# A change to a kernel

A Trainium2 kernel in Tile for eight cores. Each change is traced through the code before it is run; then its result is given, and at the end why.

## The inputs

From the reference program:

~~~python
D_MODEL = 1024
BATCH = 1
SEQ = 512
DEPTH = 2
GRID_W = 64
CTX_LEN = 256
Q_BLOCK = 128
EPS = 1e-6
ROPE_THETA = 10000.0
DA_HEADS = 4
DA_QK_DIM = 64
DA_V_DIM = 2 * DA_QK_DIM
DA_WIDTH = DA_HEADS * DA_V_DIM
GQ_HEADS = 8
GQ_KV_HEADS = 2
GQ_GROUP = GQ_HEADS // GQ_KV_HEADS
GQ_DIM = 128
GQ_WIDTH = GQ_HEADS * GQ_DIM
HY_WIDTH = 512
HY_ORDER = 2
HY_SHORT = 3
HY_EMB = 33
HY_BANDS = (HY_EMB - 1) // 2
HY_FFN = 64
HY_TARGET = 1e-2
HY_FAST_PCT = 0.3
HY_SLOW_PCT = 1.5
HY_MAX_DECAY = math.log(HY_TARGET) / HY_FAST_PCT
HY_MIN_DECAY = math.log(HY_TARGET) / HY_SLOW_PCT
HY_U = (HY_ORDER + 1) * HY_WIDTH
D_MIX = DA_WIDTH + GQ_WIDTH + HY_WIDTH
COL_SIZES = (DA_HEADS * 2 * DA_QK_DIM, DA_HEADS * 2 * DA_QK_DIM, DA_WIDTH, DA_WIDTH,
             GQ_WIDTH, GQ_KV_HEADS * GQ_DIM, GQ_KV_HEADS * GQ_DIM, GQ_WIDTH,
             HY_U, HY_WIDTH)
D_IN = sum(COL_SIZES)
kernel_name = 'hymba_style_diffattn_gqa_hyena_dit'
~~~

The reference program's inputs, by name, type and shape, before any split over the cores:

~~~text
x: bfloat16 [1, 512, 1024]
c: bfloat16 [1, 1024]
ctx: bfloat16 [1, 256, 1024]
c_ctx: bfloat16 [1024]
ada_w: bfloat16 [2, 1024, 3072]
ada_b: bfloat16 [2, 3072]
norm_g: bfloat16 [2, 1024]
w_in: bfloat16 [2, 1024, 6656]
w_out: bfloat16 [2, 2048, 1024]
da_lambda: bfloat16 [2, 4, 64]
da_subln_g: bfloat16 [2, 128]
gq_q_g: bfloat16 [2, 128]
gq_k_g: bfloat16 [2, 128]
gq_out_g: bfloat16 [2, 1024]
hy_short_w: bfloat16 [2, 3, 1536]
hy_short_b: bfloat16 [2, 1536]
hy_w1: bfloat16 [2, 33, 64]
hy_b1: bfloat16 [2, 64]
hy_w2: bfloat16 [2, 64, 64]
hy_b2: bfloat16 [2, 64]
hy_w3: bfloat16 [2, 64, 64]
hy_b3: bfloat16 [2, 64]
hy_w4: bfloat16 [2, 64, 1024]
hy_freq: bfloat16 [2, 64]
hy_bias: bfloat16 [2, 512]
hy_out_g: bfloat16 [2, 512]
final_g: bfloat16 [1024]
~~~

## The kernel

This version passes the check below. Parts that the changes do not touch are left out, as marked.

~~~python
import math
import numpy as np
import concourse.bass as bass
import concourse.tile as tile
from concourse import mybir
dt = mybir.dt
F32, BF, F16, F32R = dt.float32, dt.bfloat16, dt.float16, dt.float32r
AF = mybir.ActivationFunctionType
ALU = mybir.AluOpType
AX = mybir.AxisListType
PSUM = bass.MemoryType.PSUM
EPS = 1e-6
# ... lines 13 to 15 left out
LX, LC = 512, 256
# ... lines 17 to 65 left out
def kernel(tc, ins, outs):
    nc = tc.nc
    V, S, T, G = nc.vector, nc.scalar, nc.tensor, nc.gpsimd
# ... lines 69 to 94 left out
    with ExitStack() as es:
        P1 = es.enter_context(tc.tile_pool(name="one", bufs=1))
        P2 = es.enter_context(tc.tile_pool(name="two", bufs=2))
# ... lines 98 to 100 left out
        def mm(shape=(128, 512), d=F32, name="mm"):
            return PM.tile(list(shape), d, tag="mm", name=name)
# ... lines 103 to 105 left out
        def staging(name, items):
# ... lines 107 to 110 left out
            t = P1.tile([n, 128], BF, name=name)
# ... lines 112 to 118 left out
        def ld(eng, name, n, src, c0=0, c1=128):
            g, r = R[name]
            eng.dma_start(out=stgs[g][0][r:r + n, c0:c1], in_=src)
        def col(name, i=0, n=1, p=slice(0, 128)):
            g, r = R[name]
            return stgs[g][2][p, r + i:r + i + n]
        idb = P1.tile([128, 128], BF, name="idb")
# ... lines 126 to 128 left out
        nc.sync.dma_start(out=idb[:], in_=d_idb[:, :])
        ld(nc.scalar, "norm_g", 16, ins["norm_g"][:, :].rearrange("l (j p) -> (l j) p", p=128))
        xin = [P1.tile([128, 2, 1024], BF, tag=t, name="xin_" + t) for t in ("hck", "PtG", "rd")]
        adw = [P1.tile([128, 8, 384], BF, tag="hxk", name="adw0")]
# ... lines 133 to 139 left out
        id16 = P1.tile([128, 128], F16, name="id16")
        nc.scalar.dma_start(out=id16[:], in_=d_id16[:, :])
        for nm, key in (("b1", "hy_b1"), ("b2", "hy_b2"), ("b3", "hy_b3"), ("fr", "hy_freq")):
            ld(nc.gpsimd, nm, 1, ins[key][:, :].rearrange("(o l) i -> o (l i)", o=1))
# ... lines 144 to 157 left out
        def const(name, val, d):
            t = P1.tile([128, 128], d, name=name)
            V.memset(f32(t[:]) if d == F32R else t[:], val)
            return t
        o128 = const("o128", 1.0 / 128, F32R)
        o1024 = const("o1024", 1.0 / 1024, F32R)
        s1024 = const("s1024", 1.0 / 1024, BF)
# ... lines 165 to 170 stand in the diff
            w = ins["w_in"][l].rearrange("(k p) c -> p k c", p=128)
            offs = {"kg": [grp * 128 + 3072], "qg": [pid * 128 + 2048], "gg": [pid * 128 + 3584],
                    "ka": [head * 128 + 512], "qa": [head * 128], "ga": [head * 128 + 1536],
                    "v": [grp * 128 + 3328, head * 128 + 1024],
                    "hA": [pid * 64 + 5120, pid * 64 + 4608], "hB": [pid * 64 + 5632, pid * 64 + 6144]}
            for nm in names:
                n = 256 if nm == "v" else 128
                t = P1.tile([128, 8, n], BF, tag="w_" + nm, name=f"w_{nm}{l}")
                W[nm, l] = t
                o = offs[nm]
# ... lines 181 to 183 left out
        def load_wout_a(l, after):
            w = ins["w_out"][l]
            a = P1.tile([128, 8, 1024], BF, tag="wo_a", name=f"wo_a{l}")
            V.tensor_copy(out=a[:, 0, 0:1], in_=after)
            dsy(out=a[:], in_=w[512:1536, :].rearrange("(k p) c -> p k c", p=128))
            W["wo", l] = (W["wo", l], a)
        def load_wout_b(l, after):
            w = ins["w_out"][l]
            b = P1.tile([128, 8, 1024], BF, tag="wo_b", name=f"wo_b{l}")
            W["wo", l] = b
            for t in (b[:, 0], b[:, 4]):
                V.tensor_copy(out=t[:, 0:1], in_=after)
            dsy(out=b[:, 0:4], in_=w[0:512, :].rearrange("(k p) c -> p k c", p=128))
            dsy(out=b[:, 4:8], in_=w[1536:2048, :].rearrange("(k p) c -> p k c", p=128))
# ... lines 198 to 200 left out
        w1b = P1.tile([33, 2, 64], BF, name="w1b")
        dsy(out=w1b[:], in_=ins["hy_w1"][:, :, :].rearrange("l i j -> i l j"))
        w2b = P1.tile([128, 64], BF, name="w2b")
        dsy(out=w2b[:], in_=ins["hy_w2"][:, :, :].rearrange("l i j -> (l i) j"))
        w3b = P1.tile([128, 64], BF, name="w3b")
        dsy(out=w3b[:], in_=ins["hy_w3"][:, :, :].rearrange("l i j -> (l i) j"))
        def to_cols(i):
            t, n, _ = stgs[i]
            pt = mm((128, 128), BF, "pt")
            T.transpose(pt[:, 0:n], t[:, :], idb[0:n, 0:n])
# ... lines 211 to 217 left out
        V.tensor_scalar(out=sth[:], in0=col("c", 0, 16), scalar1=-80.0, scalar2=None, op0=ALU.max)
        S.activation(sth[:], sth[:], AF.Exp, scale=-1.0)
        V.tensor_scalar(out=sth[:], in0=sth[:], scalar1=1.0, scalar2=None, op0=ALU.add)
        V.reciprocal(sth[:], sth[:])
        sil = P1.tile([128, 16], F32, name="sil")
        V.tensor_tensor(out=sil[:], in0=sth[:], in1=col("c", 0, 16), op=ALU.mult)
        silb = P1.tile([128, 2, 16], F16, name="silb")
        V.tensor_copy(out=silb[:, 0], in_=sil[:])
        V.tensor_tensor(out=silb[:, 1], in0=sil[:], in1=silb[:, 0], op=ALU.subtract)
        silv = silb[:, :, :].rearrange("p h (c k) -> p k h c", c=2)
        adall, av1 = {}, []
# ... lines 229 to 244 left out
            every = P1.tile([128, 8, F], F32, tag="yg" if l else "ade0", name=f"ade{l}")
# ... lines 246 to 263 left out
        load_win(0, ("gg", "ga", "hB", "hA"))
        w4b = P1.tile([128, 2, 64], BF, name="w4b")
# ... lines 266 to 268 left out
        skb = P1.tile([128, 2, 64], BF, name="skb")
        dsy(out=skb[:], in_=ins["hy_bias"][:, :].rearrange("(o l) c -> o l c", o=1).to_broadcast([128, 2, 64]))
        lamb = P1.tile([128, 8, 64], BF, tag="hl0", name="lamb")
        dsy(out=lamb[:], in_=ins["da_lambda"][:, :, :].rearrange("(o l) i c -> o (l i) c", o=1).to_broadcast([128, 8, 64]))
        hxk = P1.tile([128, 8, 512], F16, tag="hxk", name="hxk0")
        hck = P1.tile([128, 8, 256], F16, tag="hck", name="hck0")
        xn = {0: P1.tile([128, 2, 1024], F32R, tag="wo_b", name="xnc"), 1: P1.tile([128, 4, 1024], F32R, tag="wo_a", name="xnx")}
        for g, tiles in ((0, [(0, 0), (0, 1)]), (1, [(1, 0), (1, 1), (2, 0), (2, 1)])):
            nt = len(tiles)
            ss = P1.tile([128, nt], F32, name=f"ss{g}")
            for i, (a, b) in enumerate(tiles):
                jk = P1.tile([128, 1024], BF, tag="rsk" if i % 2 else "th", name="junk")
# ... lines 281 to 284 left out
            rs = P1.tile([128, nt], F32, name=f"rs0_{g}")
            S.activation(ss[:], ss[:], AF.Ln, scale=1.0 / 1024, bias=eps3[:, 0:1])
            last_exp = S.activation(rs[:], ss[:], AF.Exp, scale=-0.5)
            for i, (a, b) in enumerate(tiles):
                if g and i == 3:
                    S.activation(xn[g][:, i], xin[a][:, b], AF.Identity, scale=rs[:, i:i + 1])
                else:
                    V.tensor_scalar(out=xn[g][:, i], in0=xin[a][:, b], scalar1=rs[:, i:i + 1], scalar2=None, op0=ALU.mult)
        with tc.issue_after(last_exp.ins):
            S.preload_act_table_set("silu_and_others")
        pw = mm((128, 512), F32, "pw")
        for i in range(WARM):
            T.matmul(pw[:, 0:384], lhsT=idb[:], rhs=adw[0][:, i % 8, :], start=True, stop=True)
        def h0():
            A1, SH, _ = adall[0]
            for k in range(8):
                px = mm((128, 256), F32, "pxc")
                for t in range(2):
                    T.matmul(px[:, 128 * t:128 * t + 128], lhsT=xn[0][:, t, 128 * k:128 * k + 128], rhs=identr, start=True, stop=True)
                if k % 2:
                    V.tensor_scalar(out=hck[:, k], in0=px[:], scalar1=A1[:, k, 1:2], scalar2=SH[:, k, 1:2], op0=ALU.mult, op1=ALU.add)
                else:
                    S.activation(hck[:, k], px[:], AF.Identity, scale=A1[:, k, 1:2], bias=SH[:, k, 1:2])
                if k % 4 == 3:
                    yield
            for k in range(8):
                px = mm((128, 512), F32, "pxx")
                for t in range(4):
                    T.matmul(px[:, 128 * t:128 * t + 128], lhsT=xn[1][:, t, 128 * k:128 * k + 128], rhs=identr, start=True, stop=True)
                if k % 2:
                    V.tensor_scalar(out=hxk[:, k], in0=px[:], scalar1=A1[:, k, 0:1], scalar2=SH[:, k, 0:1], op0=ALU.mult, op1=ALU.add)
                else:
# ... lines 317 to 324 stand in the diff
        for l in range(2):
            li = 0.8 - 0.6 * math.exp(-0.3 * l)
            V.tensor_scalar(out=hg[:, 2 + l:3 + l], in0=col("sub_g", l), scalar1=0.5 * (1.0 - li), scalar2=None, op0=ALU.mult)
        V.tensor_scalar(out=hg[:, 4:6], in0=col("ho_g", 0, 2), scalar1=0.5, scalar2=None, op0=ALU.mult)
        def late_loads(pay):
            ftab = P1.tile([128, 5120], F16, tag="wo_a", name="ftab")
            G.tensor_copy(out=ftab[:, 0:1], in_=pay[:, 53:54])
# ... lines 332 to 343 left out
                dsy(out=xr[64:96, :], in_=ins["ctx"][0, bass.ds(pid * 32, 32), :])
            return ftab
        rg = P1.tile([128, 2, 512], F32, name="rg")
        rd = P1.tile([128, 2, 512], F32, tag="rd", name="rd")
        dx = P1.tile([128, 2, 4, 512], F16, name="dx")
        dc = P1.tile([128, 2, 2, 256], F16, name="dc")
# ... lines 350 to 356 stand in the diff
                t = P1.tile([128, 128], F32, tag=("snd_a", "rcv_a")[i], name=f"wbd{i}")
                G.memset(t[:], 0.0)
                for l in range(2):
                    V.tensor_copy(out=t[64 * l:64 * l + 64, 64 * l:64 * l + 64], in_=wb[64 * l:64 * l + 64, :])
                wbd.append(t)
            yield
# ... lines 363 to 365 left out
            for i in range(3):
                a = P1.tile([128, 96], F32, tag="ut256", name=f"mlp_a{i}")
                kk = P1.tile([128, 96], F32, tag="gA256", name=f"mlp_k{i}")
                p = mm((128, 96), F32, "pmlp")
                T.matmul(p[:], lhsT=(w1f if i == 0 else wbd[i - 1])[:], rhs=(zt if i == 0 else hin)[:], start=True, stop=True)
                S.activation(a[:], p[:], AF.Identity, scale=col("fr"), bias=bfr[:, i:i + 1])
                G.tensor_scalar(out=kk[:], in0=a[:], scalar1=1.0 / (2 * math.pi), scalar2=MAGIC, op0=ALU.mult, op1=ALU.add)
                G.tensor_scalar(out=kk[:], in0=kk[:], scalar1=MAGIC, scalar2=-2 * math.pi, op0=ALU.subtract, op1=ALU.mult)
                G.tensor_tensor(out=a[:], in0=a[:], in1=kk[:], op=ALU.add)
                G.tensor_scalar(out=a[:], in0=a[:], scalar1=3.1415925, scalar2=-3.1415925, op0=ALU.min, op1=ALU.max)
                if i < 2:
                    hin = P1.tile([128, 96], F32, tag="mlph", name=f"mlp_h{i}")
                    S.activation(hin[:], a[:], AF.Sin)
                    yield
                else:
                    S.activation(pay[:, 6:54].bitcast(F16), a[:], AF.Sin)
            FT.append(late_loads(pay))
            evp = ada(1, pay)
            h3 = P1.tile([128, 768], F16, name="h3")
            for b, e, o in ((0, 64, 0), (64, 96, 512)):
                V.tensor_copy(out=h3[:, o:o + 8 * (e - b)].rearrange("p (r f) -> p r f", r=8), in_=evp[:, :, 6:54].bitcast(F16)[:, :, b:e])
            H3.append(h3)
            yield
        EPL = {}
        ST = {}
        def mv(l, ctx, qhalf=False):
            f, nat = (HCM if ctx else HXM)[l]
            w = 16 if ctx else 32
            def get(k):
                a = f(k)
                return a[:, :, bass.ds(half * w, w)] if qhalf else a
            return get
        def proj(w, get, n, wide=False):
            p = (s2 if wide else mm)((128, 512), F32, "pj")
# ... lines 400 to 410 stand in the diff
            pr = slice(0, np_)
            taps = [col(wn, 3 * l + j, 1, pr) for j in range(3)]
            d = P1.tile([np_, n], F32, tag=f"c{nm}{n}", name=f"c{nm}")
            S.activation(d[:], p[pr, 0:n], AF.Identity, bias=col(bn, l, 1, pr), scale=taps[1])
# ... lines 415 to 439 stand in the diff
            e = P1.tile([128, 5], F32, name=f"epl{l}")
            V.scalar_tensor_tensor(out=e[:], in0=th[:, 0:5], scalar=0.0, in1=eps3[:], op0=ALU.mult, op1=ALU.add)
            EPL["e"] = e
        def rsq(dst, src, i=0, scale=1.0):
            e = EPL["e"]
            t = P1.tile([128, 512], F32, tag="lnt", name="lnt")
            n = int(np.prod(dst.shape[1:]))
            S.activation(t[:, 0:n], src, AF.Ln, bias=e[:, i:i + 1], scale=scale)
            S.activation(dst, t[:, 0:n], AF.Exp, scale=-0.5)
        def rope_to(qn, n, rot, cos, sin, dsts):
            pr_ = mm((128, 512), F32, "pr")
            T.matmul(pr_[:, 0:n], lhsT=rot, rhs=qn[:, 0:n], start=True, stop=True)
# ... lines 452 to 456 left out
            for d, sl in dsts:
                V.tensor_tensor(out=d, in0=t1[sl, 0:n], in1=t2[sl, 0:n], op=ALU.add)
        KV = {}
        def alloc_kv(l):
            KV[l] = (P2.tile([128, 768], F32R, tag="kgT", name=f"kgT{l}"),
                     P2.tile([128, 768], F32R, tag="kaT", name=f"kaT{l}"),
                     P2.tile([128, 6, 256], F16, tag="vsb", name=f"vsb{l}"))
        def keys_g(l, ctx):
            n = LC if ctx else LX
            b = 512 if ctx else 0
            kgT, kaT, vsb = KV[l]
            full = mv(l, ctx)
            p = proj(W["kg", l], full, n, not ctx)
            k0 = P1.tile([128, 512], F32, tag="k0", name="k0")
            S.activation(k0[:, 0:n], p[:, 0:n], AF.Identity, scale=col("k_g", l))
            sq = P2.tile([128, 512], F32R, tag="sqk", name="sqk")
            S.activation(sq[:, 0:n], p[:, 0:n], AF.Square)
            pm_ = mm((128, 512), F32, "pmk")
            T.matmul(pm_[:, 0:n], lhsT=o128[:], rhs=sq[:, 0:n], start=True, stop=True)
            rs = P1.tile([128, 512], F32, tag="rsk", name="rsk")
            rsq(rs[:, 0:n], pm_[:, 0:n])
            if ctx:
                V.tensor_tensor(out=kgT[:, b:b + n], in0=k0[:, 0:n], in1=rs[:, 0:n], op=ALU.mult)
            else:
                kn = P2.tile([128, 512], F32R, tag="qn", name="kn")
                V.tensor_tensor(out=kn[:], in0=k0[:], in1=rs[:], op=ALU.mult)
                rope_to(kn, n, rotg, rg[:, 0], rg[:, 1], [(kgT[:, 0:512], slice(0, 128))])
            yield
        def keys_a(l, ctx):
            n = LC if ctx else LX
            b = 512 if ctx else 0
            _, kaT, _ = KV[l]
            p = proj(W["ka", l], mv(l, ctx), n, not ctx)
            if ctx:
                S.copy(kaT[:, b:b + n], p[:, 0:n])
            else:
                kn = P2.tile([128, 512], F32R, tag="qn", name="kna")
                S.copy(kn[:], p[:])
                rope_to(kn, n, rotd, rd[:, 0], rd[:, 1], [(kaT[:, 0:512], slice(0, 128))])
            yield
        def values(l, ctx):
            n = LC if ctx else LX
            b = 512 if ctx else 0
            vsb = KV[l][2]
            nat = (HCM if ctx else HXM)[l][1]
# ... lines 502 to 508 stand in the diff
                    S.copy(vsb[:, b // 128 + t], p[:])
                yield
        q0 = P1.tile([128, 384], F32R, name="q0")
        q1 = P1.tile([128, 384], F32R, name="q1")
        G.memset(f32(q0[:]), 0.0)
        G.memset(f32(q1[:]), 0.0)
        def queries_g(l, ctx):
            n = LC if ctx else LX
            p = proj(W["qg", l], mv(l, ctx), n, not ctx)
            sq = P2.tile([128, 512], F32R, tag="sqk", name="sqq")
            S.activation(sq[:, 0:n], p[:, 0:n], AF.Square)
            pq = mm((128, 4, 2), F32, "pq")
            nt = n // 128
            for t in range(nt):
                T.matmul(pq[:, t], lhsT=sq[:, 128 * t:128 * t + 128], rhs=o128[:, 0:2], start=True, stop=True)
            sc = P2.tile([128, 4], F32, tag="sclq", name="sclq")
            rsq(sc[:, 0:nt], pq[:, 0:nt, 0], 1, 128.0)
            qT = P1.tile([128, n], F32R, tag="qgT" if not ctx else "qgc", name="qgT")
            if ctx:
                S.activation(qT[:], p[:, 0:n], AF.Identity, scale=col("q_g", l))
            else:
                qn = P2.tile([128, 512], F32R, tag="qn", name="qn")
                S.activation(qn[:], p[:], AF.Identity, scale=col("q_g", l))
                rope_to(qn, n, rotg, rg[:, 0], rg[:, 1], [(qT[:], slice(0, 128))])
            ST[l, ctx].update(qT=qT, sclq=sc)
            yield
        def queries_a(l, ctx):
            n = (LC if ctx else LX) // 2
            p = proj(W["qa", l], mv(l, ctx, True), n)
            if ctx:
                S.mul(q0[0:64, 256:384], p[0:64, 0:n], 0.125)
                S.mul(q1[64:128, 256:384], p[64:128, 0:n], 0.125)
            else:
                qn = P2.tile([128, 512], F32R, tag="qn", name="qna")
                S.mul(qn[:, 0:n], p[:, 0:n], 0.125)
                c, s = (rd[:, i].rearrange("p (r f) -> p r f", r=8)[:, :, bass.ds(half * 32, 32)] for i in range(2))
                rope_to(qn, n, rotd, c, s, [(q0[0:64, 0:256], slice(0, 64)), (q1[64:128, 0:256], slice(64, 128))])
            yield
        neglam = []
        def lambdas():
            lp = P1.tile([128, 2, 2, 64], F32, tag="th", name="lp")
            lv = lamb[:, :, :].rearrange("p (l i t) c -> p l i t c", l=2, i=2)
            V.tensor_tensor(out=lp[:], in0=lv[:, :, :, 0, :], in1=lv[:, :, :, 1, :], op=ALU.mult)
            ls = P1.tile([128, 4], F32, name="ls")
            V.reduce_sum(out=ls[:], in_=lp[:].rearrange("p l i c -> p (l i) c"), axis=AX.X)
            z = P1.tile([128, 1], F32, name="lz")
            V.tensor_scalar(out=z[:], in0=EPL["e"][:, 0:1], scalar1=0.0, scalar2=None, op0=ALU.mult)
            le = P1.tile([128, 4], F32, name="le")
            S.activation(le[:], ls[:], AF.Exp, bias=z[:])
            for l in range(2):
                li = 0.8 - 0.6 * math.exp(-0.3 * l)
                t = P1.tile([128, 1], F32, name=f"nlam{l}")
                V.tensor_tensor(out=t[:], in0=le[:, 2 * l + 1:2 * l + 2], in1=le[:, 2 * l:2 * l + 1], op=ALU.subtract)
                V.tensor_scalar(out=t[:], in0=t[:], scalar1=-li, scalar2=None, op0=ALU.add)
                neglam.append(t)
            yield
        HF = {}
        def make_filter(l, ctx):
# ... lines 567 to 579 left out
            sq = P2.tile([128, 4, 2, 64], F32R, tag="sqk", name="hfsq")
# ... lines 581 to 589 left out
            ad = P1.tile([128, 2, 4, 64], F16, tag="us", name="hfad")
# ... lines 591 to 604 left out
        def exchange(recv, send):
            with tc.collective(replica_groups=GROUPS, shared_outs=[recv], sems=1) as cc:
                inc = cc.remote_dma_broadcast_einops(recv, send, remote_sem=cc.sems[0], rearrange="R p S f -> S p R f")
                cc.wait_inc(cc.sems[0], inc, acquire=[recv])
            yield
# ... lines 610 to 621 left out
        def hyena(l, ctx, snd):
            st_ = ST[l, ctx]
            n, ut, cA, gH = st_["n"], st_["ut"], st_["cA"], st_["gH"]
# ... lines 625 to 631 left out
            us = P1.tile([128, 4, 64], F16, tag="us", name="us")
# ... lines 633 to 647 left out
            py = mm((128, 512), F32, "py")
# ... lines 649 to 654 left out
            sq = P2.tile([128, 512], F32R, tag="sqk", name="sqh")
            V.memset(f32(sq[0:64, 0:n]), 0.0)
            S.activation(sq[hi, 0:n], zh[hi, 0:n], AF.Square)
            pm_ = mm((128, 512), F32, "pmh")
# ... lines 659 to 692 left out
        def gq_attn(l, ctx, snd):
            st_ = ST[l, ctx]
            n, qT, sc = st_["n"], st_["qT"], st_["sclq"]
            kgT, _, vsb = KV[l]
            c0, c1 = (512, 768) if ctx else (0, 768)
            w = n // 8
            Pt = P1.tile([128, 2, 256] if ctx else [128, 6, 512], F16, tag="PtGc" if ctx else "PtG", name="PtG")
            for t in range(n // 128):
                P, m = softmax_rows(qT[:, 128 * t:128 * t + 128], kgT, c0, c1, sc[:, t:t + 1], "g")
                V.tensor_scalar(out=P[:, 0:c1 - c0], in0=P[:, 0:c1 - c0], scalar1=m[:, 3:4], scalar2=None, op0=ALU.mult)
                to_keys(P, Pt, t, c1 - c0)
                yield
            nj = (c1 - c0) // 128
            O = mm((128, 512), F32, "O")
            for j in range(nj):
                T.matmul(O[:, 0:n], lhsT=vsb[:, c0 // 128 + j, 0:128], rhs=Pt[:, j, 0:n], start=(j == 0), stop=(j == nj - 1))
            sq = P2.tile([128, 512], F32R, tag="sqk", name="sqg")
            S.activation(sq[:, 0:n], O[:, 0:n], AF.Square)
            V.scalar_tensor_tensor(out=snd[:, :, 0:w], in0=dv(O[:, 0:n]), scalar=hg[:, l:l + 1], in1=dv(st_["gG"][:]), op0=ALU.mult, op1=ALU.mult)
            pm_ = mm((128, 512), F32, "pmg")
            T.matmul(pm_[:, 0:n], lhsT=o128[:], rhs=sq[:, 0:n], start=True, stop=True)
            S.copy(snd[:, :, w:2 * w].bitcast(BF), dv(pm_[:, 0:n]))
            yield
        def da_attn(l, ctx, snd):
            st_ = ST[l, ctx]
            n = st_["n"] // 2
            _, kaT, vsb = KV[l]
            c0, c1 = (512, 768) if ctx else (0, 768)
            nk = c1 - c0
            b0 = 256 if ctx else 0
            Pt = P1.tile([128, 2, 128] if ctx else [128, 6, 256], F16, tag="PtDc" if ctx else "PtD", name="PtD")
            for t in range(n // 128):
                sl = slice(b0 + 128 * t, b0 + 128 * t + 128)
                Pa, ma = softmax_rows(q0[:, sl], kaT, c0, c1, None, "a")
                Pb, mb = softmax_rows(q1[:, sl], kaT, c0, c1, None, "b")
                V.tensor_tensor(out=mb[:, 1:2], in0=mb[:, 3:4], in1=neglam[l][:], op=ALU.mult)
                dg = P2.tile([128, 2, 128], F16, tag="dg", name="dg")
                V.tensor_scalar(out=dg[:, 0], in0=id16[:], scalar1=ma[:, 3:4], scalar2=None, op0=ALU.mult)
                V.tensor_scalar(out=dg[:, 1], in0=id16[:], scalar1=mb[:, 1:2], scalar2=None, op0=ALU.mult)
                for j0 in range(0, nk // 128, 3):
                    j1 = min(j0 + 3, nk // 128)
                    pT = mm((128, 3, 128), F32, "pTa")
                    for j in range(j0, j1):
                        T.matmul(pT[:, j - j0], lhsT=Pa[:, 128 * j:128 * j + 128], rhs=dg[:, 0], start=True, stop=False)
                        T.matmul(pT[:, j - j0], lhsT=Pb[:, 128 * j:128 * j + 128], rhs=dg[:, 1], start=False, stop=True)
                    S.copy(Pt[:, j0:j1, 128 * t:128 * t + 128], pT[:, 0:j1 - j0])
                yield
            nj = nk // 128
            O = mm((128, 512), F32, "Oa")
            for j in range(nj):
                T.matmul(O[:, 0:n], lhsT=vsb[:, c0 // 128 + j, 128:256], rhs=Pt[:, j, 0:n], start=(j == 0), stop=(j == nj - 1))
            sq = P2.tile([128, 512], F32R, tag="sqk", name="sqd")
            S.activation(sq[:, 0:n], O[:, 0:n], AF.Square)
            pm_ = mm((128, 512), F32, "pmd")
            T.matmul(pm_[:, 0:n], lhsT=o128[:], rhs=sq[:, 0:n], start=True, stop=True)
            rs = P1.tile([128, 512], F32, tag="rsk", name="rsd")
            rsq(rs[:, 0:n], pm_[:, 0:n])
            oa = P1.tile([128, 256], F32, tag="zh", name="oa")
# ... lines 751 to 798 stand in the diff
                js = slice(4 * jj, 4 * jj + 4)
                for j4 in range(4):
# ... lines 801 to 844 stand in the diff
                px = mm((128, 4, 96), BF, "px")
                for k in range(4):
                    T.transpose(px[:, k, :], xr[:, 128 * (4 * kk + k):128 * (4 * kk + k) + 128], idb[0:96, 0:96])
                V.tensor_copy(out=xT[:, 4 * kk:4 * kk + 4, :], in_=px[:])
            yield
        def call(f, *a):
            f(*a)
            yield
        def chain(*gens):
            for g in gens:
                yield from g
        def weave(*pairs):
            live = [[g, n] for g, n in pairs]
            while live:
                for it in list(live):
                    for _ in range(it[1]):
                        if next(it[0], live) is live:
                            live.remove(it)
                            break
# ... lines 864 to 909 stand in the diff
        nc.sync.dma_start(out=out[0].rearrange("(r p) c -> p r c", p=64), in_=ev[:])
~~~

## The check

Each version is built for the chip and then run in the instruction-level simulator with its race detector on. The run must end, and the outputs must be finite and agree with the reference within bounds. A version can fail by a data race, a semaphore race, a deadlock, NaN or inf, wrong values, a read of memory that it has not written, or a refusal by the build. The simulator fills memory that was never written with NaN and refuses most reads of bytes that still belong to an earlier tile. Tile gives a tile its slot at its first write; tiles of one tag take their slots in the order in which the code first writes them, while other ready work may be reordered; a deadlock over slots is found when the kernel is built.

## Change 1, to the kernel above

~~~diff
--- before.py
+++ after.py
@@ -165,6 +165,8 @@
         eps3 = P1.tile([128, 5], F32, name="eps3")
         for i, e in enumerate((EPS, EPS * 128, EPS / (HYS * HYS), EPS * LX * LX, EPS * LC * LC)):
             V.memset(eps3[:, i:i + 1], e)
+        one1 = P1.tile([128, 1], F32, name="one1")
+        V.memset(one1[:], 1.0)
         W = {}
         dsy = nc.sync.dma_start
         def load_win(l, names):
@@ -317,8 +319,8 @@
                     S.activation(hxk[:, k], px[:], AF.Identity, scale=A1[:, k, 0:1], bias=SH[:, k, 0:1])
                 if k % 4 == 3:
                     yield
-        HXM = {0: (lambda k: hxk[:, k, :].rearrange("p (r f) -> p r f", r=8), hxk)}
-        HCM = {0: (lambda k: hck[:, k, :].rearrange("p (r f) -> p r f", r=8), hck)}
+        HXM = {0: (lambda k: hxk[:, k, :].rearrange("p (r f) -> p r f", r=8), lambda k, t: hxk[:, k, 128 * t:128 * t + 128])}
+        HCM = {0: (lambda k: hck[:, k, :].rearrange("p (r f) -> p r f", r=8), lambda k, t: hck[:, k, 128 * t:128 * t + 128])}
         to_cols(1)
         hg = P1.tile([128, 6], F32, name="hg")
         V.tensor_scalar(out=hg[:, 0:2], in0=col("go_g", 0, 2), scalar1=0.5, scalar2=None, op0=ALU.mult)
@@ -350,7 +352,7 @@
         xr = P1.tile([96, 1024], BF, tag="hxt", name="xr")
         H3, FT = [], []
         def mlp():
-            w1f = P1.tile([33, 128], F32, tag="mh", name="w1f")
+            w1f = P1.tile([33, 128], F32, tag="mh64", name="w1f")
             V.tensor_copy(out=w1f[:], in_=w1b[:].rearrange("p l j -> p (l j)"))
             wbd = []
             for i, wb in enumerate((w2b, w3b)):
@@ -400,11 +402,17 @@
             for k in range(8):
                 T.matmul(p[:, 0:n], lhsT=w[:, k, :], rhs=get(k), start=(k == 0), stop=(k == 7))
             return p
-        def gate_of(p, n, tag, pr=slice(0, 128)):
+        def gate_of(l, p, n, tag, pr=slice(0, 128)):
             th = P1.tile([128, 512], F32, tag="th", name="th")
-            EPL["th"] = S.activation(th[pr, 0:n], p[pr, 0:n], AF.Tanh, scale=0.5)
             g = P1.tile([128, n], F16, tag=f"{tag}{n}", name=tag)
-            V.scalar_tensor_tensor(out=g[pr], in0=th[pr, 0:n], scalar=1.0, in1=p[pr, 0:n], op0=ALU.add, op1=ALU.mult)
+            if l == 0:
+                EPL["th"] = S.activation(th[pr, 0:n], p[pr, 0:n], AF.Tanh, scale=0.5)
+                V.scalar_tensor_tensor(out=g[pr], in0=th[pr, 0:n], scalar=1.0, in1=p[pr, 0:n], op0=ALU.add, op1=ALU.mult)
+            else:
+                S.activation(th[pr, 0:n], p[pr, 0:n], AF.Exp, scale=-1.0)
+                S.activation(th[pr, 0:n], th[pr, 0:n], AF.Ln, bias=one1[pr])
+                S.activation(th[pr, 0:n], th[pr, 0:n], AF.Exp, scale=-1.0)
+                V.scalar_tensor_tensor(out=g[pr], in0=th[pr, 0:n], scalar=2.0, in1=p[pr, 0:n], op0=ALU.mult, op1=ALU.mult)
             return g, th
         def short_conv(l, p, nm, np_, n, ctx):
             wn, bn = ("wA", "bA") if nm == "hA" else ("wB", "bB")
@@ -415,25 +423,28 @@
             V.scalar_tensor_tensor(out=d[:, 1:n], in0=p[pr, 0:n - 1], scalar=taps[0], in1=d[:, 1:n], op0=ALU.mult, op1=ALU.add)
             V.scalar_tensor_tensor(out=d[:, 0:n - 1], in0=p[pr, 1:n], scalar=taps[2], in1=d[:, 0:n - 1], op0=ALU.mult, op1=ALU.add)
             return d
-        def gates(l, ctx):
+        def gates_h(l, ctx):
             n = LC if ctx else LX
-            full, hq = mv(l, ctx), mv(l, ctx, True)
+            full = mv(l, ctx)
             p = proj(W["hA", l], full, n, True)
             cA = short_conv(l, p, "hA", 128, n, ctx)
             yield
             p = proj(W["hB", l], full, n, False)
-            gH, th = gate_of(p, n, "gH", slice(64, 128))
+            gH, th = gate_of(l, p, n, "gH", slice(64, 128))
             cB = short_conv(l, p, "hB", 64, n, ctx)
-            yield
-            p = proj(W["gg", l], full, n, True)
-            gG, th = gate_of(p, n, "gG")
-            yield
-            p = proj(W["ga", l], hq, n // 2)
-            gA, th = gate_of(p, n // 2, "gA")
-            yield
             ut = P1.tile([64, n], F16, tag=f"ut{n}", name="ut")
             G.tensor_tensor(out=ut[:], in0=cA[0:64, :], in1=cB[:], op=ALU.mult)
-            ST[l, ctx] = dict(gG=gG, gA=gA, gH=gH, cA=cA, ut=ut, n=n, th=th)
+            ST[l, ctx] = dict(gH=gH, cA=cA, ut=ut, n=n)
+            yield
+        def gates_o(l, ctx):
+            n = LC if ctx else LX
+            p = proj(W["gg", l], mv(l, ctx), n, True)
+            gG, th = gate_of(l, p, n, "gG")
+            yield
+            p = proj(W["ga", l], mv(l, ctx, True), n // 2)
+            gA, th = gate_of(l, p, n // 2, "gA")
+            ST[l, ctx].update(gG=gG, gA=gA, th=th)
+            yield
         def phase(l, th):
             with tc.issue_after(EPL["th"].ins):
                 S.preload_act_table_set(NLE)
@@ -502,7 +513,7 @@
             for t in range(n // 128):
                 p = mm((128, 256), F32, "pv")
                 for k in range(8):
-                    T.matmul(p[:], lhsT=nat[:, k, 128 * t:128 * t + 128], rhs=W["v", l][:, k, :], start=(k == 0), stop=(k == 7))
+                    T.matmul(p[:], lhsT=nat(k, t), rhs=W["v", l][:, k, :], start=(k == 0), stop=(k == 7))
                 if t % 2:
                     V.tensor_copy(out=vsb[:, b // 128 + t], in_=p[:])
                 else:
@@ -751,48 +762,47 @@
             V.scalar_tensor_tensor(out=oa[:, 0:n], in0=O[:, 0:n], scalar=hg[:, 2 + l:3 + l], in1=st_["gA"][:], op0=ALU.mult, op1=ALU.mult)
             V.tensor_tensor(out=snd, in0=dv(oa[:, 0:n]), in1=dv(rs[:, 0:n]), op=ALU.mult)
             yield
-        def rms_scale(rcv, w, i, nm, scale=1.0):
+        def out_part(l, ctx, rcv, c0, lhs, rhs, i, nm, scale=1.0):
+            w = 32 if ctx else 64
             pm_ = mm((128, 96), F32, "pst")
             for r in range(8):
                 T.matmul(pm_[:, 0:w], lhsT=s1024[:], rhs=rcv[:, r, w:2 * w].bitcast(BF), start=(r == 0), stop=(r == 7))
-            rs = P1.tile([128, 64], F32, tag="rst" + nm, name="rst")
-            rsq(rs[:, 0:w], pm_[:, 0:w], i, scale)
-            return rs
-        def out_hg(l, ctx, rh, rg_):
+            rs = P1.tile([128, w], F32, tag=f"rst{nm}{w}", name="rst")
+            rsq(rs[:], pm_[:, 0:w], i, scale)
+            py = mm((128, 8, w), F32, "py" + nm)
+            nr = len(rhs)
+            for j in range(8):
+                for r in range(nr):
+                    T.matmul(py[:, j], lhsT=lhs[:, c0 + r, 128 * j:128 * j + 128], rhs=rhs[r], start=(r == 0), stop=(r == nr - 1))
+            t = P1.tile([128, 8, w], F32, tag={"h64": "yg", "g64": "hxt", "h32": "ygc", "g32": "yhc"}[f"{nm}{w}"], name="y" + nm)
+            V.tensor_tensor(out=t[:], in0=py[:], in1=rs[:].unsqueeze(1).to_broadcast([128, 8, w]), op=ALU.mult)
+            return t
+        YT = {}
+        def out_h(l, ctx, rh):
+            w = 32 if ctx else 64
+            b, _ = W["wo", l]
+            mh = P1.tile([128, 4, w], F16, tag=f"mh{w}", name="mh")
+            rv = rh.rearrange("p (i t) f -> p i t f", t=2)
+            V.tensor_copy(out=mh[0:64], in_=rv[0:64, :, 0, 0:w])
+            S.copy(mh[64:128], rv[64:128, :, 1, 0:w])
+            YT[l, ctx] = out_part(l, ctx, rh, 4, b, [mh[:, i] for i in range(4)], 2, "h", 2.0)
+            yield
+        def out_g(l, ctx, rg_):
             w = 32 if ctx else 64
             xs = xT[:, :, 64:96] if ctx else xT[:, :, 0:64]
-            b, a = W["wo", l]
-            rs = rms_scale(rh, w, 2, "h", 2.0)
-            mh = P1.tile([128, 4, 64], F16, tag="mh", name="mh")
-            rv = rh.rearrange("p (i t) f -> p i t f", t=2)
-            for t in range(2):
-                pr = slice(64 * t, 64 * t + 64)
-                V.tensor_tensor(out=mh[pr, :, 0:w], in0=rv[pr, :, t, 0:w], in1=rs[pr, 0:w].unsqueeze(1).to_broadcast([64, 4, w]), op=ALU.mult)
-            yield
-            rs = rms_scale(rg_, w, 0, "g")
-            mg = P1.tile([128, 8, 64], F16, tag="us", name="mg")
-            V.tensor_tensor(out=mg[:, :, 0:w], in0=rg_[:, :, 0:w], in1=rs[:, 0:w].unsqueeze(1).to_broadcast([128, 8, w]), op=ALU.mult)
-            yield
-            t = P1.tile([128, 8, 64], F32, tag="yg", name="yg")
+            _, a = W["wo", l]
             gt = adall[l][2][:, :, int(ctx):int(ctx) + 1].to_broadcast([128, 8, w])
-            for jj in range(2):
-                py = mm((128, 4, w), F32, "pyr")
-                js = slice(4 * jj, 4 * jj + 4)
-                for j4 in range(4):
-                    j = 4 * jj + j4
-                    for i in range(4):
-                        T.matmul(py[:, j4], lhsT=b[:, 4 + i, 128 * j:128 * j + 128], rhs=mh[:, i, 0:w], start=(i == 0), stop=False)
-                    for r in range(8):
-                        T.matmul(py[:, j4], lhsT=a[:, r, 128 * j:128 * j + 128], rhs=mg[:, r, 0:w], start=False, stop=(r == 7))
-                    yield
-                V.tensor_tensor(out=t[:, js, 0:w], in0=py[:], in1=gt[:, js], op=ALU.mult)
-                V.tensor_tensor(out=xs[:, js], in0=xs[:, js], in1=t[:, js, 0:w], op=ALU.add)
+            t = out_part(l, ctx, rg_, 0, a, [rg_[:, r, 0:w] for r in range(8)], 0, "g")
+            y = YT[l, ctx]
+            V.tensor_tensor(out=t[:], in0=t[:], in1=y[:], op=ALU.add)
+            V.tensor_tensor(out=t[:], in0=t[:], in1=gt, op=ALU.mult)
+            V.tensor_tensor(out=xs, in0=xs, in1=t[:], op=ALU.add)
             yield
         def out_a(l, ctx, ra):
             w = 32 if ctx else 64
             xs = xT[:, :, 64:96] if ctx else xT[:, :, 0:64]
             b, _ = W["wo", l]
-            t = P1.tile([128, 8, 64], F32, tag="yg", name="yg2")
+            t = P1.tile([128, 8, w], F32, tag="ygc" if ctx else "yg", name="yg2")
             gt = adall[l][2][:, :, int(ctx):int(ctx) + 1].to_broadcast([128, 8, w])
             for jj in range(2):
                 py = mm((128, 4, w), F32, "pya")
@@ -801,44 +811,43 @@
                     j = 4 * jj + j4
                     for h in range(4):
                         T.matmul(py[:, j4], lhsT=b[:, h, 128 * j:128 * j + 128], rhs=ra[:, 2 * h:2 * h + 2, :], start=(h == 0), stop=(h == 3))
-                V.tensor_tensor(out=t[:, js, 0:w], in0=py[:], in1=gt[:, js], op=ALU.mult)
-                V.tensor_tensor(out=xs[:, js], in0=xs[:, js], in1=t[:, js, 0:w], op=ALU.add)
-                yield
-        def norm_own(ctx):
+                V.tensor_tensor(out=t[:, js], in0=py[:], in1=gt[:, js], op=ALU.mult)
+                V.tensor_tensor(out=xs[:, js], in0=xs[:, js], in1=t[:, js], op=ALU.add)
+            yield
+        def sq_own(ctx):
             w = 32 if ctx else 64
             xs = xT[:, :, 64:96] if ctx else xT[:, :, 0:64]
             sq = P1.tile([128, 8, 64], F32R, tag="zh", name="sqx")
-            pm_ = mm((128, 96), F32, "pms")
             for jj in range(2):
                 js = slice(4 * jj, 4 * jj + 4)
                 S.activation(sq[:, js, 0:w], xs[:, js], AF.Square)
-                for k in range(4 * jj, 4 * jj + 4):
-                    T.matmul(pm_[:, 0:w], lhsT=o1024[:], rhs=sq[:, k, 0:w], start=(k == 0), stop=(k == 7))
-            rs = P1.tile([128, 64], F32, tag="rsx", name="rsx")
-            rsq(rs[:, 0:w], pm_[:, 0:w])
-            return xs, rs[:, 0:w].unsqueeze(1).to_broadcast([128, 8, w]), w
+            return xs, sq, w
         def next_h(ctx):
             A1, SH, _ = adall[1]
             i = int(ctx)
-            xs, rb, w = norm_own(ctx)
-            t = P1.tile([128, 8, 64], F32, tag="hxt", name="hxt")
-            V.tensor_tensor(out=t[:, :, 0:w], in0=xs, in1=A1[:, :, i:i + 1].to_broadcast([128, 8, w]), op=ALU.mult)
-            V.tensor_tensor(out=t[:, :, 0:w], in0=t[:, :, 0:w], in1=rb, op=ALU.mult)
-            hl = P1.tile([128, 8, w], F16, tag="mh" if ctx else "hl0", name=f"hl{i}")
-            V.tensor_tensor(out=hl[:], in0=t[:, :, 0:w], in1=SH[:, :, i:i + 1].to_broadcast([128, 8, w]), op=ALU.add)
+            xs, sq, w = sq_own(ctx)
+            pm_ = mm((128, 96), F32, "pms")
+            for k in range(8):
+                T.matmul(pm_[:, 0:w], lhsT=o1024[:], rhs=sq[:, k, 0:w], start=(k == 0), stop=(k == 7))
+            rs = P1.tile([128, 64], F32, tag="rsx", name="rsx")
+            rsq(rs[:, 0:w], pm_[:, 0:w])
+            t = P1.tile([128, 8, w], F32, tag="yhc" if ctx else "hxt", name="hxt")
+            V.tensor_tensor(out=t[:], in0=xs, in1=A1[:, :, i:i + 1].to_broadcast([128, 8, w]), op=ALU.mult)
+            hl = P1.tile([128, 8, w], F16, tag="hlc" if ctx else "hl0", name=f"hl{i}")
+            V.tensor_tensor(out=t[:], in0=t[:], in1=rs[:, 0:w].unsqueeze(1).to_broadcast([128, 8, w]), op=ALU.mult)
+            V.tensor_tensor(out=hl[:], in0=t[:], in1=SH[:, :, i:i + 1].to_broadcast([128, 8, w]), op=ALU.add)
             ST["hl", ctx] = hl
             yield
         def share_h(ctx):
             hl = ST["hl", ctx]
             w = 32 if ctx else 64
-            h = P1.tile([128, 8, 8, w], F16, tag="hc" if ctx else "wo_a", name=f"hall{i}")
+            c = 128 // w
+            h = P1.tile([128, 8, 8, w], F16, tag="hck" if ctx else "hxk", name=f"hall{int(ctx)}")
             with tc.collective(replica_groups=GROUPS, shared_outs=[h[:]], sems=1) as cc:
                 inc = cc.remote_dma_broadcast_einops(h[:].rearrange("p r k f -> p r (k f)"), hl[:].rearrange("p k f -> p (k f)"), remote_sem=cc.sems[0], repeat="R p f -> S p R f")
                 cc.wait_inc(cc.sems[0], inc, acquire=[h[:]])
-            nat = P1.tile([128, 8, 8 * w], F16, tag="hck" if ctx else "hxk", name=f"hnat{i}")
-            for kk in range(2):
-                V.tensor_copy(out=nat[:, 4 * kk:4 * kk + 4, :].rearrange("p k (r f) -> p k r f", r=8), in_=h[:].rearrange("p r k f -> p k r f")[:, 4 * kk:4 * kk + 4])
-            (HCM if ctx else HXM)[1] = (lambda k: h[:, :, k, :], nat)
+            (HCM if ctx else HXM)[1] = (lambda k: h[:, :, k, :], lambda k, t: h[:, c * t:c * t + c, k, :])
+            ST["hall", ctx] = h
             yield
         def own_rows():
             for kk in range(2):
@@ -864,46 +873,55 @@
         def run(*gens):
             weave((chain(*gens), 1))
         xT = P1.tile([128, 8, 96], F32, name="xT")
-        weave((chain(h0(), gates(0, True), gates(0, False)), 1), (mlp(), 1))
+        weave((chain(h0(), gates_h(0, True), gates_o(0, True), gates_h(0, False), gates_o(0, False)), 1), (mlp(), 1))
         phase(0, ST[0, False]["th"])
         load_win(1, ("hA", "hB", "gg", "ga"))
         alloc_kv(0)
         (sc, rc), (sct, rct) = slabs(True)
         (sx, rx), _ = slabs(False)
         weave((chain(keys_g(0, False), queries_g(0, False), make_filter(0, False), values(0, False), keys_a(0, False), queries_a(0, False), own_rows()), 1),
-              (chain(keys_g(0, True), queries_g(0, True), values(0, True), keys_a(0, True), queries_a(0, True), lambdas()), 1))
+              (chain(keys_g(0, True), queries_g(0, True), values(0, True), keys_a(0, True), queries_a(0, True), lambdas(), make_filter(0, True), make_filter(1, False)), 1))
         load_wout_b(0, av1[0][:, 0, 0:1])
+        load_wout_a(0, av1[0][:, 0, 0:1])
         load_win(1, ("kg", "qg", "v", "ka", "qa"))
         weave((chain(gq_attn(0, False, sx[2]), exchange(rx[2], sx[2])), 2),
               (chain(hyena(0, False, sx[0]), exchange(rx[0], sx[0])), 1),
-              (chain(make_filter(0, True), gq_attn(0, True, sc[2])), 1))
+              (chain(gq_attn(0, True, sc[2])), 1))
         weave((chain(da_attn(0, False, sx[1]), exchange(rx[1], sx[1])), 2),
-              (chain(make_filter(1, False), call(load_wout_a, 0, av1[0][:, 0, 0:1]), da_attn(0, True, sc[1]), hyena(0, True, sc[0]), exchange(rct[:], sct[:])), 1))
-        run(out_hg(0, False, rx[0], rx[2]), out_a(0, False, rx[1]), next_h(False), share_h(False))
-        run(out_hg(0, True, rc[0], rc[2]), out_a(0, True, rc[1]), next_h(True), share_h(True))
+              (chain(da_attn(0, True, sc[1]), hyena(0, True, sc[0]), exchange(rct[:], sct[:])), 1))
+        run(out_h(0, False, rx[0]), out_g(0, False, rx[2]), out_a(0, False, rx[1]), next_h(False), share_h(False))
+        run(out_h(0, True, rc[0]), out_g(0, True, rc[2]), out_a(0, True, rc[1]), next_h(True), share_h(True))
         alloc_kv(1)
-        run(gates(1, False))
-        phase(1, ST[1, False]["th"])
+        load_wout_b(1, ST["hall", True][:, 7, 7, 31:32])
+        load_wout_a(1, ST["hall", True][:, 7, 7, 31:32])
         (sx, rx), _ = slabs(False)
-        weave((chain(keys_g(1, False), queries_g(1, False), values(1, False), keys_a(1, False), queries_a(1, False)), 1),
-              (chain(keys_g(1, True), keys_a(1, True), values(1, True)), 1))
-        load_wout_b(1, HXM[1][1][:, 7, 511:512])
-        load_wout_a(1, HXM[1][1][:, 7, 511:512])
+        run(gates_h(1, False))
+        weave((chain(keys_g(1, False), queries_g(1, False), gates_o(1, False), values(1, False), keys_a(1, False), queries_a(1, False)), 1),
+              (chain(hyena(1, False, sx[0]), exchange(rx[0], sx[0]), keys_g(1, True), keys_a(1, True), values(1, True)), 1))
         weave((chain(gq_attn(1, False, sx[2]), exchange(rx[2], sx[2])), 2),
-              (chain(hyena(1, False, sx[0]), exchange(rx[0], sx[0])), 1))
-        run(da_attn(1, False, sx[1]), exchange(rx[1], sx[1]))
-        run(out_hg(1, False, rx[0], rx[2]), out_a(1, False, rx[1]))
-        xs, rb, w = norm_own(False)
-        t = P1.tile([128, 8, 64], F32, tag="hxt", name="xft")
+              (chain(da_attn(1, False, sx[1]), exchange(rx[1], sx[1])), 1))
+        run(out_h(1, False, rx[0]), out_g(1, False, rx[2]), out_a(1, False, rx[1]))
+        xs, sq, w = sq_own(False)
+        t = P1.tile([128, 8, 64], BF, tag="hl0", name="xft")
         V.tensor_tensor(out=t[:], in0=xs, in1=col("final_g", 0, 8).unsqueeze(2).to_broadcast([128, 8, 64]), op=ALU.mult)
-        ob = P1.tile([128, 8, 64], BF, tag="hl0", name="ob")
-        V.tensor_tensor(out=ob[:], in0=t[:], in1=rb, op=ALU.mult)
-        pf = mm((64, 8, 128), BF, "pf")
+        pm_ = mm((64, 4, 2), F32, "pmf")
         for k in range(8):
-            T.transpose(pf[:, k, :], ob[:, k, :], idb[:, :])
+            T.matmul(pm_[:, 0], lhsT=sq[:, k, :], rhs=o1024[:, 0:2], start=(k == 0), stop=(k == 7))
+        rs = P1.tile([64, 2], F32, tag="rsx", name="rsf")
+        ln = P1.tile([64, 2], F32, tag="lnt", name="lnf")
+        S.activation(ln[:], pm_[:, 0], AF.Ln, bias=EPL["e"][0:64, 0:1])
+        S.activation(rs[:], ln[:], AF.Exp, scale=-0.5)
         orow = P1.tile([64, 1024], BF, tag="yg", name="orow")
-        V.tensor_copy(out=orow[:], in_=pf[:].rearrange("p k c -> p (k c)"))
         ev = P1.tile([64, 8, 1024], BF, tag="wo_b", name="ev")
+        for b in range(2):
+            cs = slice(512 * b, 512 * b + 512)
+            pf = mm((64, 4, 128), BF, "pf")
+            for k in range(4):
+                T.transpose(pf[:, k, :], t[:, 4 * b + k, :], idb[:, :])
+            if b:
+                V.tensor_scalar(out=orow[:, cs], in0=pf[:].rearrange("p k c -> p (k c)"), scalar1=rs[:, 0:1], scalar2=None, op0=ALU.mult)
+            else:
+                S.activation(orow[:, cs], pf[:].rearrange("p k c -> p (k c)"), AF.Identity, scale=rs[:, 0:1])
         with tc.collective(replica_groups=GROUPS, shared_outs=[ev[:]], sems=1) as cc:
             inc = cc.remote_dma_broadcast_einops(ev[:], orow[:], remote_sem=cc.sems[0], repeat="R p f -> S p R f")
             cc.wait_inc(cc.sems[0], inc, acquire=[ev[:]])
~~~

### Trace

1. Hunks in order.
- A tile `one1` [128,1] F32 is added.
- `HXM`/`HCM` second entries become lambdas `(k, t)`.
- `w1f` moves from tag `mh` to `mh64`.
- `gate_of` gains `l`, with an Exp/Ln/Exp path at l=1.
- `gates` splits into `gates_h` and `gates_o`; `ut` and the `ST` dict move.
- `values` calls `nat(k, t)`.
- `rms_scale`/`out_hg` become `out_part`, `out_h`, `out_g` (tags `rst*`, `yg`, `hxt`, `ygc`, `yhc`, `mh32/64`).
- `norm_own` becomes `sq_own`, `next_h` takes `hlc`/`yhc`, and `share_h` receives into `hxk`/`hck` with no copy.
- The driver moves both filters, `load_wout_a/b` and hyena of layer 1; it drops `phase(1, ...)` and rewrites the final norm.

2. `gate_of`, l=1: is it the same function? `th` = exp(-p), then ln(th+1) through `bias=one1[pr]`, then exp(-that), which is sigmoid(p). `scalar=2.0 ... op0=ALU.mult, op1=ALU.mult` gives 2·p·sigmoid(p). The l=0 path gives (1+tanh(p/2))·p, the same quantity. `V.memset(one1[:], 1.0)` writes the bias before any use, and `pr` = 64..127 selects 64 rows for 64 rows. `p` is the only PSUM input of the V instruction, as the Trainium skill's PSUM page requires.

3. Who needs the removed `phase(1, ...)`? `rsq` reads `EPL["e"]`, set by `phase(0, ...)` in a tile with its own name `epl0`, so the values stay. `phase` reads `EPL["th"].ins`, written only at l=0; its one remaining call follows the layer-0 gates. Layer 1 has Exp, Ln, Square, Identity and copies, and no Tanh.

4. Split gates: does each key exist before its read? `gates_h` makes the dict with gH, cA, ut, n. `gates_o(0,·)` follows in the chain and updates gG, gA, th; `phase(0, ST[0, False]["th"])` comes after. In layer 1, `run(gates_h(1, False))` precedes `queries_g(1, False)`, which updates qT, and `hyena(1, False)`, which reads n, ut, cA, gH. `gG`/`gA` are read in the attention weave, after `gates_o(1, False)` has been drained. All are found.

5. The mlp weave: `ut256` is shared by `mlp_a*` and the context `ut`. `h0` yields four times (k=3 and 7, twice). `mlp` yields after `wbd`, i=0, i=1 and the end, also four. So `gates_h(0, True)` starts in round 5, after every `mlp_a`. `w1f` is 512 bytes and `mh` w=64 is 4·64·2=512 bytes; its reader is the i=0 matmul, long before `out_h`.

6. `share_h`: h is [128,8,8,w] F16, 8192 bytes at w=64 and 4096 at w=32, equal to `hxk0` and `hck0`. All readers of `hxk0` (gates, keys, queries, values of layer 0) stand earlier in the code, so the slot can come free. Remote writes arrive under `shared_outs=[h[:]]` and are consumed after `wait_inc(... acquire=[h[:]])`. Could a peer write before this core lets go? The declaration hands that to the collective, in the form the exchanges also use.

7. Indices of `nat`: c = 128//64 = 2. For t=0, `h[:, 0:2, k, :]` is tokens 0..127; t=1 gives ranks 2,3; t=3 gives 6,7. For context c=4: t=0 ranks 0..3, t=1 ranks 4..7. The token order r·w+f equals that of `h[:, :, k, :]` used for keys. The operand is partitions by [2,64] or [4,32], 128 columns, later dims being element steps inside the row. The stationary operand is thus a two-level free pattern; the SBUF page describes operands as step/count pairs, so it is expressible.

8. `out_part`: is moving the scale past the matmul legal? `s1024` is constant, so `pm_` is equal on every partition and depends only on token f; `rs[f]` therefore factors out of the sum over channels. The h part gets i=2, scale 2.0, the g part i=0, matching the former calls. `py` [128,8,64] F32 is 2048 bytes, one bank. Groups j=0..7 run one after another, each start to stop, so the clearing of written-bits by the next `start` harms no open sum. `rhs=rg_[:, r, 0:w]` replaces a F16 product; `ra` was already fed as received, in the same way. `mh` rows 0..63 come from t=0 by V and 64..127 from t=1 by S: all 128 rows are written before the matmuls.

9. Slots there: `yg` holds y_h (2048 bytes) until `out_g` adds it; `out_a` then takes `yg`, after that read in code order. `hxt` goes xr, y_g, then next_h's t, each after the last reader. Context uses `ygc`, `yhc`, then `ygc`, `yhc` again, in the same order. No cycle. Space: `hc` (4096) goes; `ygc`, `yhc`, `hlc`, `mh32` add 1024+1024+512+256, with small `rst` tiles. Growth is absent.

10. Weight loads: `load_wout_b(0)` sets `W["wo",0]=b`, and `load_wout_a(0)` then makes (b, a). Tag `wo_a` held `ftab`; its readers must precede. Both remaining `make_filter` calls are now in the earlier weave, drained before. Formerly the wo_a load stood before `hyena(0, True)`, so hyena likely does not hold `ftab`. Layer 1: `after=ST["hall", True][:, 7, 7, 31:32]` is the last element of a [8,8,32] tile, in range and acquired; wo tiles of layer 0 are last read by `out_a(0, True)`, earlier.

11. Filters: `make_filter(1, False)` now runs before `hyena(0, False)` reads its filter. If both results share one bufs=1 tag, the second write waits for a later reader. Formerly (1,False) preceded `hyena(0, True)`, so (0,True) and (1,False) coexisted, but (0,False) with (1,False) is not shown. Lines 567 to 604 carry the tags and are mostly left out. Within the weave, the context chain yields seven times before `make_filter(0, True)`, so it begins in round 8; the other chain enters its filter in round 3. They overlap only if that filter yields six times or more, which is also unseen.

12. Layer-1 weaves: `gq_attn` with `da_attn` use separate `PtG` and `PtD`; their sq, O and pm_ live within one step. `hyena(1, False)` beside keys shares `sqk` (two slots), used and released in a step in the printed parts. `zh` is hyena's, and `oa` comes in the following weave. No cross-hold is visible.

13. Final norm: `pm_[:, 0]` is [64,2] = sq[:,k,:] transposed times o1024's two columns, K=128, eight accumulating matmuls: the mean square per token row. The bias is `EPL["e"][0:64, 0:1]`, EPS. `t` is BF, and transposes give pf [64,4,128] BF, 1024 bytes. `orow` halves b=0 (S) and b=1 (V) cover columns 0..511 and 512..1023. Row scaling by `rs[:, 0:1]` is the token scale.

14. Weighing: no printed line fails. The riskiest new access is the remote write of `hall` into `hxk`, closed by `shared_outs` and `acquire` with all layer-0 readers earlier. The remaining doubt is a slot deadlock over unseen filter tags in step 11. The forecast is a pass.

Verdict before the run: it passes the check (chance of passing: 74 in 100).

### Result

The version was refused by the build.

~~~text
AssertionError: matmul: the stationary operand (lhsT) lowers to [[4096, 128], [512, 2], [1, 64]], which must be a [K, M] pattern with exactly one free dimension (got 3 dims including the partition dim); slice or rearrange lhsT so its free dims merge (the compiler back end: "RHS AP can only have one free dimension")
~~~

## Trying a fix

The message refuses a stationary operand with two free dimensions. Its numbers fit the second entry of `HXM[1]`, `h[:, c * t:c * t + c, k, :]`: a row of `h` is 8·8·64 = 4096 elements, one rank is 8·64 = 512, and c = 128 // 64 = 2, hence [512, 2] and [1, 64]. Ranks lie 512 apart, so the 64-column runs cannot merge. The change set this off by dropping the `nat` copy in `share_h`. `HCM[1]` has the same slip with four runs of 32. The key projections pass such views as `rhs`, the moving side. A repair can give `values` 128 adjacent columns per k. A full copy in `wo_a` would wait for weights that `out_g(0, True)` still reads; staging one token block fits the idle 2048-byte slots `yg` and `hxt`.

~~~diff
--- before.py
+++ after.py
@@ -512,7 +512,10 @@
             nat = (HCM if ctx else HXM)[l][1]
             for t in range(n // 128):
+                if l:
+                    ht = P1.tile([128, 8, 128], F16, tag="hxt" if t % 2 else "yg", name="ht")
+                    V.tensor_copy(out=ht[:].rearrange("p k (r f) -> p k r f", f=32 if ctx else 64), in_=nat(t))
                 p = mm((128, 256), F32, "pv")
                 for k in range(8):
-                    T.matmul(p[:], lhsT=nat(k, t), rhs=W["v", l][:, k, :], start=(k == 0), stop=(k == 7))
+                    T.matmul(p[:], lhsT=ht[:, k, :] if l else nat(k, t), rhs=W["v", l][:, k, :], start=(k == 0), stop=(k == 7))
                 if t % 2:
                     V.tensor_copy(out=vsb[:, b // 128 + t], in_=p[:])
@@ -847,5 +850,5 @@
                 inc = cc.remote_dma_broadcast_einops(h[:].rearrange("p r k f -> p r (k f)"), hl[:].rearrange("p k f -> p (k f)"), remote_sem=cc.sems[0], repeat="R p f -> S p R f")
                 cc.wait_inc(cc.sems[0], inc, acquire=[h[:]])
-            (HCM if ctx else HXM)[1] = (lambda k: h[:, :, k, :], lambda k, t: h[:, c * t:c * t + c, k, :])
+            (HCM if ctx else HXM)[1] = (lambda k: h[:, :, k, :], lambda t: h[:].rearrange("p r k f -> p k r f")[:, :, c * t:c * t + c])
             ST["hall", ctx] = h
             yield
~~~

Each stationary operand becomes one run of 128 elements, in layer 1 for both streams, with the same token order. The staging tile takes 8·128·2 = 2048 bytes, the size of the printed `yg` and `hxt` tiles, so those slots need not grow. It is written and read inside one step; the former tenants are read earlier and `out_h` and `out_g` of layer 1 come later. The risks are unseen filter tags and whatever the early refusal hid. Chance of passing: 73 in 100.

The patched version passed the check.

The run confirms that one free dimension satisfies the build and that no second fault was hidden; the patched version was not run on a chip. The patch cures the fault, giving up the copy-free receive for layer 1's six value blocks. A full copy in `wo_a` inside `share_h(False)` would wait until `out_g(0, True)` has read the weights. The context blocks were not tested alone.

## Why change 1 failed

The rule comes from the message: a matmul's stationary operand must be a `[K, M]` pattern with exactly one free dimension. Two runs merge into one only where the step between them equals their length.

Before the change, the `nat` copies in `share_h` put the tokens of each k side by side, so `lhsT=nat[:, k, 128 * t:128 * t + 128]` was one run.

On a chip. The build refuses this version, so no program exists and nothing reaches a chip.

The trace in hindsight. Step 7 went wrong. It worked out the operand correctly, "partitions by [2,64] or [4,32], 128 columns", and then closed with "so it is expressible". That assumed the SBUF page's general step/count description, which allows several free dims, also covers what a matmul accepts as `lhsT`.

The printed code gave a warning. In the kernel before the change, the views given to matmuls divide by side: `rearrange("p (r f) -> p r f", r=8)` goes to `rhs`, and a plain slice goes to `lhsT`. Step 1 noted "with no copy" and step 6 looked at the new receive only through slots and arrival; neither asked what the copy served.

Step 14's "no printed line fails" rests on step 7 and falls with it. The slot doubt of step 11, which step 14 kept as its remaining doubt, is not what the build reported. The patched version keeps that filter order and passes.

To carry over. When a change gives a matmul's `lhsT` a new view, as by removing a copy and reading the received layout, write out the operand's step and count pairs and check that its free dims merge into one. A multi-dim view accepted as `rhs` does not show that it is accepted as `lhsT`.
